# A change to a kernel

A Trainium2 kernel in Tile. Each change is traced through the code before it is run; then its result is given, and at the end why.

## The inputs

From the reference program:

~~~python
D_MODEL = 1024
BATCH = 1
SEQ = 1024
DEPTH = 1
CTX_LEN = 256
GRID_W = 64
GDN_HEADS = 4
GDN_HEAD_DIM = 128
GDN_WIDTH = GDN_HEADS * GDN_HEAD_DIM
CONV_W = 5
CHUNK = 64
ROPE_BASE = 10000.0
NA_HEADS = 8
NA_HEAD_DIM = 64
NA_WIDTH = NA_HEADS * NA_HEAD_DIM
NA_ROWS = 8
NA_COLS = 16
MIX_WIDTH = GDN_WIDTH + NA_WIDTH
IN_COLS = 4 * GDN_WIDTH + 4 * GDN_HEADS + 3 * NA_WIDTH
N_EXPERTS = 16
CAPACITY_FACTOR = 2
D_EXPERT = 1024
EPS = 1e-6
kernel_name = 'hybrid_gdn_natten_ec_dit_block'
_drawn_inputs = setup_inputs
def setup_inputs(seed: int = 0) -> dict:
    key = jax.random.key(seed)
    ks = jax.random.split(key, 20)
    f32 = jnp.float32
    nrm = lambda k, shape, s: jax.random.normal(k, shape, f32) * s
    D = D_MODEL
    dt = jnp.exp(jax.random.uniform(ks[11], (DEPTH, 2, GDN_HEADS), f32, math.log(1e-3), math.log(1e-1)))
    return {
        'x': nrm(ks[0], (BATCH, SEQ, D), 1.0),
        'c': nrm(ks[1], (BATCH, D), 1.0),
        'ctx': nrm(ks[2], (BATCH, CTX_LEN, D), 1.0),
        'c_ctx': nrm(ks[3], (D,), 1.0),
        'w_mod': nrm(ks[4], (DEPTH, D, 6 * D), 0.5 * D ** -0.5),
        'b_mod': nrm(ks[5], (DEPTH, 6 * D), 0.02),
        'norm_mix': 1.0 + nrm(ks[6], (DEPTH, D), 0.1),
        'norm_ffn': 1.0 + nrm(ks[7], (DEPTH, D), 0.1),
        'w_in': nrm(ks[8], (DEPTH, D, IN_COLS), D ** -0.5),
        'conv_qkv': nrm(ks[9], (DEPTH, CONV_W, 3 * GDN_WIDTH), CONV_W ** -0.5),
        'a_log': jnp.log(jax.random.uniform(ks[10], (DEPTH, 2, GDN_HEADS), f32, 1.0, 16.0)),
        'dt_bias': dt + jnp.log(-jnp.expm1(-dt)),
        'gdn_norm': 1.0 + nrm(ks[12], (DEPTH, GDN_HEAD_DIM), 0.1),
        'na_rpb': nrm(ks[13], (DEPTH, NA_HEADS, 2 * NA_ROWS - 1, 2 * NA_COLS - 1), 0.2),
        'w_out': nrm(ks[14], (DEPTH, MIX_WIDTH, D), MIX_WIDTH ** -0.5),
        'w_router': nrm(ks[15], (DEPTH, D, N_EXPERTS), D ** -0.5),
        'w_gate': nrm(ks[16], (DEPTH, N_EXPERTS, D, D_EXPERT), D ** -0.5),
        'w_up': nrm(ks[17], (DEPTH, N_EXPERTS, D, D_EXPERT), D ** -0.5),
        'w_down': nrm(ks[18], (DEPTH, N_EXPERTS, D_EXPERT, D), D_EXPERT ** -0.5),
        'final_norm': 1.0 + nrm(ks[19], (D,), 0.1),
    }
def setup_inputs(seed=0):
    import zlib
    import numpy as np
    out = dict(_drawn_inputs(seed))
    spreads = {}
    factors = {'ctx': 2.694,
     'b_mod': 3.59,
     'norm_ffn': 3.024,
     'a_log': 3.766,
     'gdn_norm': 4.137,
     'na_rpb': 8.0}
    for name, (base, spread) in spreads.items():
        noise = np.random.default_rng([zlib.crc32(name.encode()), seed]).standard_normal(out[name].shape)
        drawn = base * np.exp(spread * noise) if base else spread * noise
        out[name] = __import__('jax').numpy.asarray(drawn.astype(out[name].dtype))
    for name, factor in factors.items():
        out[name] = (out[name] * factor).astype(out[name].dtype)
    return out
~~~

## The kernel

This version passes the check below. Parts that the changes do not touch are left out, as marked.

~~~python
import math
from contextlib import ExitStack, nullcontext
import concourse.bass as bass
import concourse.tile as tile
from concourse import mybir
FT = mybir.dt.float32
FR = mybir.dt.float32r
BF = mybir.dt.bfloat16
I32 = mybir.dt.int32
U32 = mybir.dt.uint32
AF = mybir.ActivationFunctionType
OP = mybir.AluOpType
AX = mybir.AxisListType
PSUM = bass.MemoryType.PSUM
DRAM = bass.MemoryType.DRAM
D = 1024
# ... lines 17 to 19 left out
KD = 8
GH = 4
NH = 8
W = 64
NE = 16
CAP = 128
EPS = 1e-6
NEG = -1.0e30
def bc(ap, n):
    return ap.to_broadcast([ap.shape[0], n])
class Kern:
    def __init__(self, tc, a, out, dbg=None, upto=99):
# ... lines 32 to 34 left out
        self.es = ExitStack()
        self.tail = self.last_ix = None
    def dump(self, name, ap):
        if name in self.dbg:
            self.nc.sync.dma_start(self.dbg[name], ap)
    def split(self, hi, lo, src):
        self.nc.scalar.activation(hi, src, AF.Copy)
        self.nc.vector.tensor_tensor(lo, src, hi, op=OP.subtract)
    def weight(self, pool, src, n, tag, bufs=2):
        nc = self.nc
        w = pool.tile([128, KD, n], FT, name=tag + "f", tag=tag + "f", bufs=1)
        nc.sync.dma_start(w, src)
        hi = pool.tile([128, KD, n], FR, name=tag + "h", tag=tag + "h", bufs=bufs)
        lo = pool.tile([128, KD, n], FR, name=tag + "l", tag=tag + "l", bufs=bufs)
        nc.scalar.activation(hi, w, AF.Copy)
        nc.gpsimd.tensor_tensor(lo, w, hi, op=OP.subtract)
# ... lines 51 to 56 left out
    def behind(self, f):
        if self.tail is None:
# ... lines 59 to 64 left out
    def run(self):
        tc, nc = self.tc, self.nc
        es = self.es
        self.pool = lambda name, **kw: tc.tile_pool(name=name, bufs=1, reuse_waits="tile", **kw)
        self.cons = es.enter_context(tc.tile_pool(name="cons", bufs=1))
        self.dram = es.enter_context(tc.tile_pool(name="dram", bufs=1, space=DRAM))
# ... lines 71 to 77 left out
        self.kTd = d([10, 128, GH * 128], FT, name="kTd")
        self.qTd = d([8, 128, GH * 128], FT, name="qTd")
        self.knd = d([10, 128, GH * 128], FT, name="knd")
        self.vnd = d([10, 128, GH * 128], FT, name="vnd")
        self.sgd = d([GH, 128, T], FT, name="sgd")
        self.attd = d([2, 8, 128, GH * 128], FT, name="attd")
        self.Ttd = d([2, 10, 128, GH * 128], FT, name="Ttd")
# ... lines 85 to 87 left out
        hpool = self.pool("hT")
        self.hp = hpool.__enter__()
        self.hTh = self.hp.tile([128, KD, TA], FR, name="hTh")
        self.hTl = self.hp.tile([128, KD, TA], FR, name="hTl")
        gwpool = self.pool("gw")
        self.gw = gwpool.__enter__()
        mpool = self.pool("mrp")
        self.mp = mpool.__enter__()
        mps = self.pool("mrps", space=PSUM)
        self.mps = mps.__enter__()
        self.stage_in()
        gpool, self.es_na, self.es_mo, self.es_mix = ExitStack(), ExitStack(), ExitStack(), ExitStack()
        self.gp = gpool.enter_context(self.pool("gdn", side="right"))
        self.stage_gdn_proj()
        mps.__exit__(None, None, None)
        mpool.__exit__(None, None, None)
# ... lines 104 to 110 stand in the diff
            self.top()
            self.stage_moe()
            wpool.__exit__(None, None, None)
        self.es_mo.close()
        self.es_mix.close()
        gpool.close()
        es.close()
    def consts(self):
        nc, c = self.nc, self.cons
        self.ident = c.tile([128, 128], FT, name="ident")
        nc.gpsimd.memset(self.ident, 1.0)
        nc.gpsimd.affine_select(self.ident, self.ident, pattern=[[-1, 128]], compare_op=OP.is_equal,
                                fill=0.0, base=0, channel_multiplier=1)
        self.mhalf = c.tile([128, 32], FT, name="mhalf")
        nc.gpsimd.memset(self.mhalf, -0.5)
        self.st32 = c.tile([128, KD, 32], FT, name="st32")
        nc.gpsimd.memset(self.st32, 0.0)
        self.cs = c.tile([128, KD], FT, name="cs")
        self.one = c.tile([128, 128], FT, name="one")
        nc.gpsimd.memset(self.one, 1.0)
        self.sel = c.tile([128, 2], FT, name="sel")
        s4 = c.tile([128, 2, 4], FT, name="s4")
        nc.gpsimd.memset(s4, 1.0)
        nc.gpsimd.affine_select(s4, s4, pattern=[[-1, 2], [-32, 4]], compare_op=OP.is_equal, fill=0.0,
                                base=0, channel_multiplier=1)
        nc.vector.tensor_reduce(self.sel, s4, axis=AX.X, op=OP.add)
        self.osc = c.tile([128, 8, GH], FT, name="osc")
    def stage_in(self):
        tc, nc, a = self.tc, self.nc, self.a
        hh, hl = self.hTh, self.hTl
        with ExitStack() as st:
            p = st.enter_context(self.pool("modp"))
            ps = st.enter_context(self.pool("modps", space=PSUM))
            cc = p.tile([128, 2, KD], FT, name="cc")
            nc.scalar.dma_start(cc[:, 0], a["c_t"])
            nc.scalar.dma_start(cc[:, 1], a["cc_t"])
            bm = p.tile([128, 6 * KD], FT, name="bm")
            nc.scalar.dma_start(bm, a["b_mod_t"])
            nm = p.tile([128, KD], FT, name="nm")
            nc.scalar.dma_start(nm, a["norm_mix_t"])
            for i in range(2):
                nc.scalar.activation(self.st32[:, :, i], cc[:, i], AF.Silu)
            nc.vector.tensor_copy(self.cs, self.st32[:, :, 0])
            aff = p.tile([128, 2, 2, KD], FT, name="aff")
            msd = ps.tile([128, 2, KD, 2], FT, name="msd")
            for half in range(2):
                ks = slice(4 * half, 4 * half + 4)
                for seg in (1, 0):
                    c0 = seg * D + half * 512
                    acc = self.mps.tile([128, 512], FT, name="macc", bufs=1)
                    for kk in range(2):
                        w = self.mp.tile([128, 4, 512], FT, name="wmr", bufs=3)
                        nc.sync.dma_start(w, a["w_mod"][kk * 512:kk * 512 + 512, c0:c0 + 512].rearrange(
                            "(k p) n -> p k n", p=128))
                        for g in range(4):
                            nc.tensor.matmul(acc[32 * g:32 * g + 32], self.st32[:, 4 * kk + g], w[:, g],
                                             start=kk == 0, stop=kk == 1, tile_position=(0, 32 * g))
                    m = p.tile([128, 512], FT, name="mrow", bufs=2)
                    nc.scalar.activation(m, acc, AF.Copy)
                    for j in range(4):
                        nc.tensor.matmul(msd[:, seg, 4 * half + j], m[:, j * 128:(j + 1) * 128], self.sel, start=True,
                                         stop=True)
                for i in range(2):
                    nc.vector.tensor_tensor(aff[:, 0, i, ks], msd[:, 1, ks, i], bm[:, KD + 4 * half:KD + 4 * half + 4],
                                            op=OP.add)
                    nc.vector.scalar_tensor_tensor(aff[:, 0, i, ks], aff[:, 0, i, ks], 1.0, nm[:, ks], op0=OP.add,
                                                   op1=OP.mult)
                    nc.vector.tensor_tensor(aff[:, 1, i, ks], msd[:, 0, ks, i], bm[:, ks], op=OP.add)
            xts, vl, vh = [], p.tile([128, KD, 528], FR, name="vl"), p.tile([128, KD, 528], FR, name="vh")
            for i in range(10):
# ... lines 181 to 186 left out
                if i == 0:
                    for k in range(KD):
# ... lines 189 to 191 left out
            def front(i):
# ... lines 193 to 200 left out
                for q in range(2):
                    tp = ps.tile([128, 4, 128], FT, name="xtp", bufs=2)
                    hx = p.tile([128, 4, 128], FT, name="hx", bufs=2)
                    for j in range(4):
                        k = 4 * q + j
                        nc.tensor.transpose(tp[:, j], xt[:, k * 128:(k + 1) * 128], self.ident)
                    for j in range(4):
                        k = 4 * q + j
                        sc, sh = aff[:, 0, s, k:k + 1], aff[:, 1, s, k:k + 1]
                        if q == 0:
                            nc.scalar.activation(hx[:, j], tp[:, j], AF.Identity, scale=sc, bias=sh)
                        else:
                            nc.vector.tensor_scalar(hx[:, j], tp[:, j], sc, sh, op0=OP.mult, op1=OP.add)
                    ks = slice(4 * q, 4 * q + 4)
                    self.split(hh[:, ks, sl], hl[:, ks, sl], hx)
            def values(i):
# ... lines 217 to 219 left out
                for j in range(2):
                    acc = ps.tile([128, 512], FT, name="vproj", bufs=4)
                    js = slice(j * 264, j * 264 + 264)
                    for k in range(KD):
                        self.mm3(acc[:, :264], hh[:, k, sl], hl[:, k, sl], vh[:, k, js], vl[:, k, js], k == 0,
                                 k == KD - 1)
                    nc.scalar.activation(nv[:, j * 256:j * 256 + 256], acc[:, :256], AF.Copy)
                    nc.vector.tensor_copy(ab[:, j], acc[:, 256:264])
# ... lines 228 to 238 left out
    def mod_row(self, j):
# ... lines 240 to 243 left out
        acc = p.tile([128, 512], FT, name="mac", bufs=1)
        for kk in range(2):
            w = p.tile([128, 4, 512], FT, name="wmr", bufs=3)
            nc.sync.dma_start(w, self.a["w_mod"][kk * 512:kk * 512 + 512, c0:c0 + 512].rearrange(
                "(k p) n -> p k n", p=128))
            for g in range(4):
                k = 4 * kk + g
# ... lines 251 to 259 left out
    def na_proj(self, p, ps, pr, t):
# ... lines 261 to 263 left out
        for (c0, n), acc in zip(lens, outs):
# ... lines 265 to 274 left out
    def gate(self, p, ps, h):
        nc = self.nc
        accs = self.project(ps, self.a["w_gdn"][12 + h], self.LAT, "proj", 3)
        for half in range(2):
            sg = p.tile([128, 512], FT, name="pst", bufs=3)
# ... lines 280 to 282 left out
    def project(self, ps, src, lens, tag, bufs):
        wh, wl = self.weight(self.gw, src, 128, "gw")
        outs = []
        for c0, n in lens:
            acc = ps.tile([128, 512], FT, name=tag, bufs=bufs)
# ... lines 288 to 299 left out
    def stage_gdn_proj(self):
# ... lines 301 to 306 left out
        with ExitStack() as st:
# ... lines 308 to 328 left out
            def head(kind, h):
                gi = 4 * kind + h
                outs = self.project(ps, a["w_gdn"][gi], self.LAT if kind == 0 else self.LAT + ((T, TC),), "gproj", 4)
                for c0, n, accs in ((0, T, outs[:2]), (T, TC, outs[2:])):
# ... lines 333 to 358 left out
                    def keys(tp, n0, m):
                        kn = p.tile([128, 4, 128], FT, name="kst", bufs=3)
                        nc.scalar.activation(kn[:, :m], tp[:, :m], AF.Copy)
                        nc.sync.dma_start(self.knd[n0:n0 + m, :, h * 128:h * 128 + 128].rearrange("n p d -> p n d"),
                                          kn[:, :m])
                        norms(kn, n0, m, self.ssk)
# ... lines 365 to 368 left out
                    def values(tp, n0, m):
                        vn = p.tile([128, 4, 128], FT, name="kst", bufs=3)
                        for j in range(m):
                            nc.scalar.activation(vn[:, j], tp[:, j], AF.Copy, scale=nk[:, n0 + j, h:h + 1])
                        nc.sync.dma_start(self.vnd[n0:n0 + m, :, h * 128:h * 128 + 128].rearrange("n p d -> p n d"),
                                          vn[:, :m])
# ... lines 375 to 381 left out
            nc.scalar.activation(flat(nk), flat(self.ssk), AF.Sqrt, bias=eps)
# ... lines 383 to 393 left out
            self.dump("qT", self.qTd)
            self.dump("kT", self.kTd)
            self.dump("ssk", flat(self.ssk))
            self.dump("osc", flat(self.osc))
            self.dump("vnd", self.vnd)
            self.dump("knd", self.knd)
    def decays(self, p, ps):
# ... lines 401 to 404 left out
        nc.sync.dma_start(ad[:, 0], a["a_log"].to_broadcast([128, 8]))
        nc.sync.dma_start(ad[:, 1], a["dt_bias"].to_broadcast([128, 8]))
# ... lines 407 to 412 left out
        nc.scalar.activation(t, t, AF.Exp, scale=-1.0)
        nc.scalar.activation(t, t, AF.Ln, bias=1.0)
        nc.vector.scalar_tensor_tensor(t, z, 0.0, t, op0=OP.max, op1=OP.add)
        ea = p.tile([128, 8], FT, name="ea")
        nc.scalar.activation(ea, ad[:, 0], AF.Exp)
# ... lines 418 to 426 left out
        nc.gpsimd.affine_select(tri[:, 0], tri[:, 0], pattern=[[1, 128]], compare_op=OP.is_ge, fill=0.0, base=0,
                                channel_multiplier=-1)
        nc.gpsimd.affine_select(tri[:, 1], tri[:, 1], pattern=[[-1, 128]], compare_op=OP.is_ge, fill=0.0, base=0,
                                channel_multiplier=1)
        acc = ps.tile([128, 512], FT, name="A", bufs=4)
        for d in range(2):
            nc.tensor.matmul(acc[:, d * 40:d * 40 + 40], tri[:, d], g[:, d], start=True, stop=True)
        nc.tensor.matmul(acc[:, 80:160], self.one, g.rearrange("p d n h -> p (d n h)"), start=True, stop=True)
        dec = gp.tile([128, 6, 2, 10, GH], FT, name="dec")
        gc, lb, neg, egl, kds, eg = (dec[:, i] for i in range(6))
        flat = lambda x: x.rearrange("p d n h -> p (d n h)")
        nc.vector.tensor_copy(flat(gc), acc[:, 0:80])
        lnb = t[:, 1].rearrange("p n (d h) -> p n d h", d=2)
        for d in range(2):
            nc.vector.scalar_tensor_tensor(lb[:, d], lnb[:, :, d], -1.0, lk, op0=OP.mult, op1=OP.subtract)
        nc.vector.tensor_tensor(flat(kds), acc[:, 80:160], flat(gc), op=OP.subtract)
        nc.vector.tensor_tensor(flat(kds), flat(kds), flat(lb), op=OP.add)
        nc.scalar.activation(flat(egl), acc[:, 80:160], AF.Exp)
# ... lines 445 to 529 stand in the diff
            k = (j + 4) % 8
            for f in range(2):
                fs = slice(f * 512, f * 512 + 512)
                wof = self.wo.tile([128, 512], FT, name="wof")
                nc.sync.dma_start(wof, a["w_out"][k * 128:(k + 1) * 128, fs])
                self.split(self.woh[:, k, fs], self.wol[:, k, fs], wof)
            next(blocks, None)
        for _ in blocks:
            pass
        self.dump("yna", self.yna)
        es.close()
    def prep(self, n):
        nc, p, ps = self.nc, self.p, self.ps
        lat = n < 8
        flat = lambda t: t.rearrange("p h j -> p (h j)")
        kT = p.tile([128, GH, 128], FT, name="kT", bufs=2)
        nc.sync.dma_start(flat(kT), self.kTd[n])
        if lat:
            qT = p.tile([128, GH, 128], FT, name="qT", bufs=2)
            nc.sync.dma_start(flat(qT), self.qTd[n])
        E = []
# ... lines 551 to 564 stand in the diff
            nc.tensor.matmul(kk[:, h], kT[:, h], kT[:, h], start=True, stop=True)
        M = p.tile([128, GH, 128], FT, name="M", bufs=10)
        nc.gpsimd.tensor_tensor(M, E[0], E[1], op=OP.add)
        nc.vector.tensor_tensor(M, M, kk, op=OP.mult)
        if lat:
            qq = ps.tile([128, GH, 128], FT, name="A", bufs=4)
            for h in range(GH):
                nc.tensor.matmul(qq[:, h], kT[:, h], qT[:, h], start=True, stop=True)
            for d in range(2):
                nc.vector.tensor_tensor(E[d], E[d], qq, op=OP.mult)
                nc.sync.dma_start(self.attd[d, n], E[d].rearrange("p h j -> p (h j)"))
        self.U[n] = M
    def invert(self, chunks, hooks):
        nc, p = self.nc, self.p
        blk = lambda name: p.tile([128, 32, 32], FT, name=name, tag="inv", bufs=9)
        Dg = blk("Dg")
        nc.gpsimd.memset(Dg, 0.0)
        for ci, n in enumerate(chunks):
            M = self.U[n]
            for b in range(4):
                r = slice(32 * b, 32 * b + 32)
                nc.vector.tensor_copy(Dg[r, 4 * ci:4 * ci + 4], M[r, :, r])
        L = blk("Lb")
        nc.vector.transpose(L.rearrange("p i j -> p (i j)"), Dg.rearrange("p u i -> p i u"))
        X = [blk(f"X{d}") for d in range(2)]
        for d in range(2):
            nc.gpsimd.memset(X[d], 0.0)
            nc.gpsimd.memset(X[d].rearrange("p i j -> p (i j)")[:, 0:1024:33], 1.0)
        for s in range(31):
            for d in range(2):
                if d == 0:
                    j, rows, cols = s, slice(s + 1, 32), slice(0, s + 1)
                else:
                    j, rows, cols = 31 - s, slice(0, 31 - s), slice(31 - s, 32)
                nr, ncol = 31 - s, s + 1
                tmp = p.tile([128, 256], FT, name=f"xtmp{d}", bufs=1)
                eng = nc.gpsimd if d and s % 2 else nc.vector
                tv = tmp[:, :nr * ncol].rearrange("p (r c) -> p r c", c=ncol)
                eng.tensor_tensor(tv, L[:, rows, j:j + 1].to_broadcast([128, nr, ncol]),
                                        X[d][:, j:j + 1, cols].to_broadcast([128, nr, ncol]), op=OP.mult)
                eng.tensor_tensor(X[d][:, rows, cols], X[d][:, rows, cols], tv, op=OP.subtract)
            for f in hooks.get(s, ()):
                f()
        out = {}
        for d in range(2):
            xn, xt = blk(f"XN{d}"), blk(f"XT{d}")
            nc.vector.transpose(xn.rearrange("p u c -> p c u"), X[d].rearrange("p i c -> p c i"))
            nc.vector.transpose(xt.rearrange("p u i -> p i u"), X[d])
            out["N", d], out["T", d] = xn, xt
        return out
    def merge(self, n, X, ci):
        nc, p, ps = self.nc, self.p, self.ps
        P, Q = self.mg[2 * (self.Tsi % 2):2 * (self.Tsi % 2) + 2]
        M = self.U[n]
        us = slice(4 * ci, 4 * ci + 4)
        Tt = self.Ts[2 * (self.Tsi % 2):2 * (self.Tsi % 2) + 2]
        self.Tsi += 1
# ... lines 622 to 628 left out
        def neg(dst, src):
            nc.scalar.activation(dst, src, AF.Copy, scale=-1.0)
        def negv(dst, src):
            nc.vector.tensor_scalar(dst, src, -1.0, None, op0=OP.mult)
# ... lines 633 to 635 left out
        for b in range(4):
            r = B[b]
            copy(P[r, :, r], X["N", b % 2][r, us])
            nc.scalar.activation(Q[r, :, r], X["T", 1 - b % 2][r, us], AF.Copy)
            for d in range(2):
                nc.gpsimd.tensor_scalar(Tt[d][r, :, r], X["T", d][r, us], 1.0, 0.0, op0=OP.mult, op1=OP.add)
        v = mm4(M, P)
        V = p.tile([128, GH, 128], FT, name="V", bufs=2)
        nc.scalar.activation(V, v, AF.Copy)
# ... lines 645 to 668 left out
    def na_blocks(self):
# ... lines 670 to 672 left out
        def load(pr):
            Q, KK = [], []
            bias = p.tile([128, 2560], FT, name="bias", bufs=2)
# ... lines 676 to 688 left out
        for pr in range(4):
# ... lines 690 to 710 left out
    def na_scores(self, p, ps, b, Q, KK, bias):
# ... lines 712 to 717 left out
        S = ps.tile([128, 1536], FT, name="S", bufs=1)
        P = []
        def products():
            for i in range(2):
                lat = S[:, 512 - n:512] if i == 0 else S[:, 1024:1024 + n]
                con = S[:, 512:768] if i == 0 else S[:, 768:1024]
# ... lines 724 to 728 left out
        for i in range(2):
            pt = p.tile([128, 640], FT, name="P", bufs=8)
            s0, b0 = (512 - n, bo) if i == 0 else (768, bo + n)
            nc.vector.tensor_tensor_reduce(pt[:, :n + TC], S[:, s0:s0 + n + TC], bias[:, b0:b0 + n + TC], 1.0, NEG,
# ... lines 733 to 735 left out
        for i in range(2):
            nc.scalar.activation(P[i][:, :n + TC], P[i][:, :n + TC], AF.Exp, bias=sm[:, i, 0:1],
# ... lines 738 to 742 left out
    def na_turn(self, p, ps, pr, b, yT, P):
# ... lines 744 to 748 left out
        for c0 in range(0, 2 * nch, 4):
            part = chunks[c0:c0 + 4]
            tp = ps.tile([128, 4, 128], FT, name="tp", bufs=self.tpb)
            self.behind(lambda: [nc.tensor.transpose(tp[:, g], P[i][:, j * 128:(j + 1) * 128], self.ident)
                                 for g, (i, j) in enumerate(part)][-1])
            for i in range(2):
                js = [(g, j) for g, (h, j) in enumerate(part) if h == i]
                if js:
                    (g0, j0), m = js[0], len(js)
                    dst = PT[i][:, j0 * 128:(j0 + m) * 128]
                    nc.scalar.activation(dst, tp[:, g0:g0 + m].rearrange("p g t -> p (g t)"), AF.Copy)
        return pr, b, yT, PT
    def na_values(self, p, ps, nav, pr, b, yT, PT):
# ... lines 762 to 765 left out
        def products():
            for i in range(2):
                h = 2 * pr + i
                for j in range(nch):
                    kb = j if i == 0 else (j - 2) % nch
                    vb = lo + kb if kb < nb else 8 + kb - nb
# ... lines 772 to 777 left out
        nc.scalar.activation(yg, y.rearrange("p (r c) -> p r c", c=8), AF.Copy)
        if b == 7 and pr < 3:
            nc.sync.dma_start(self.yna[pr], yT)
        self.yl = yT
    def scan(self, p, ps, d, n, first, last):
        nc = self.nc
        dec = self.dec
        S = self.S.get(d)
        def get(name, src):
# ... lines 787 to 835 stand in the diff
            nc.vector.tensor_tensor(q1, q1, pa, op=OP.add)
            nc.sync.dma_start(self.od[d, n], q1.rearrange("p h e -> p (h e)"))
    def row(self, pool, src, name):
        t = pool.tile([128, D], FT, name=name)
        self.nc.sync.dma_start(t, src.to_broadcast([128, D]))
        return t
    def rms(self, pool, x, sq):
# ... lines 843 to 848 left out
    def stage_mix_out(self):
        tc, nc, a = self.tc, self.nc, self.a
        tk = self.tk
        self.afN = tk.tile([128, 8, NE], FT, name="afN")
        cand = [tk.tile([128, 64], FT, name=f"cand{j}") for j in range(2)]
        done = [tk.tile([128, 128], FT, name=f"done{j}") for j in range(2)]
# ... lines 855 to 857 left out
        def place(n, at):
            g, t = (n // 2, n % 2) if n < 6 else (n - 3, 0)
            for h in range(2):
                nc.scalar.activation(rows(cand[g % 2], 64 * t + 32 * h), at[:, 64 * h:64 * h + 64], AF.Copy,
                                     scale=1.0 if (n > 0) == (h > 0) else -1.0)
        def sorted_rows(x, r):
            for d in (64, 32, 16, 8, 4, 2, 1):
                y = tk.tile([128, 128], FT, name="bit", bufs=6)[0:r]
                pair = lambda t: t.rearrange("p (n two d) -> p n two d", two=2, d=d)
                for i, op in enumerate((OP.max, OP.min)):
# ... lines 868 to 870 left out
        def ranked_halves(g, nt):
            r = 64 * nt - 16
            src, dst = cand[g % 2][0:r], done[g % 2][0:r]
            for i in range(8):
                s8 = slice(i * 8, i * 8 + 8)
                nc.vector.max(dst[:, s8], src)
                if i < 7:
                    nc.vector.match_replace(src, dst[:, s8], src, -2.0)
        def ranked_tiles(g, nt):
            dst = done[g % 2]
            for t in range(nt):
                nc.scalar.activation(rows(dst, 64 * t)[:, 64:128], rows(dst, 64 * t + 32)[:, 0:64], AF.Copy, scale=-1.0)
            y = sorted_rows(dst[0:64 * nt - 48], 64 * nt - 48)
            return [rows(y, 64 * t) for t in range(nt)]
        def best_of(best, new):
            up = tk.tile([NE, 128], FT, name="up", bufs=2)
            nc.scalar.activation(up, new, AF.Copy, scale=-1.0)
            x = tk.tile([128, 128], FT, name="bit", bufs=6)[0:NE]
# ... lines 889 to 895 stand in the diff
            nc.sync.dma_start(gn, a["gdn_norm_t"])
            ys, yos, xts, x1s, hTs, lgs, chain = {}, {}, {}, {}, {}, {}, []
            def mixed(n):
                sl = slice(n * 128, n * 128 + 128)
                o = p.tile([128, 2, GH, 128], FT, name="of", bufs=2)
                nc.sync.dma_start(o.rearrange("p d h e -> p d (h e)"), self.od[:, n].rearrange("d p e -> p d e"))
                sg = p.tile([128, GH, 128], FT, name="sgt", bufs=2)
                nc.sync.dma_start(sg, self.sgd[:, :, sl].rearrange("h p t -> p h t"))
# ... lines 904 to 918 left out
                for h in range(GH):
                    nc.scalar.activation(ov[:, h], ov[:, h], AF.Copy, scale=r[:, h:h + 1])
                yh = p.tile([128, KD, 128], FR, name="yh", bufs=2)
                yl = p.tile([128, KD, 128], FR, name="yl", bufs=2)
                for ks, y in ((slice(4, 7), yn), (slice(7, 8), self.yl[:, sl])):
                    nc.scalar.activation(yh[:, ks], y, AF.Copy)
                    (nc.vector if n < 4 else nc.gpsimd).tensor_tensor(yl[:, ks], y, yh[:, ks], op=OP.subtract)
                ys[n] = yh, yl, ov, sg
            def gated(n):
                yh, yl, ov, sg = ys[n]
                tp = ps.tile([128, GH, 128], FT, name="otp", bufs=1)
                self.behind(lambda: [nc.tensor.transpose(tp[:, h], ov[:, h], self.ident) for h in range(GH)][-1])
                nc.vector.scalar_tensor_tensor(sg, tp, gn, sg, op0=OP.mult, op1=OP.mult)
                self.split(yh[:, 0:4], yl[:, 0:4], sg)
# ... lines 933 to 940 left out
            def residual(n):
# ... lines 942 to 959 left out
                else:
                    if n < 4:
                        nc.vector.scalar_tensor_tensor(h, x1, r1, a2, op0=OP.mult, op1=OP.mult)
                    else:
                        nc.scalar.activation(h, x1, AF.Copy, scale=r1)
# ... lines 965 to 967 left out
            def transposed(n):
                hTs[n] = p.tile([128, KD, 128], FT, name="h2T", bufs=2)
                tp = [ps.tile([128, 4, 128], FT, name="htp", bufs=2) for q in range(2)]
                self.behind(lambda: [nc.tensor.transpose(tp[k // 4][:, k % 4], x1s[n][:, k * 128:(k + 1) * 128],
                                                         self.ident) for k in range(KD)][-1])
                for q in range(2):
                    nc.scalar.activation(hTs[n][:, 4 * q:4 * q + 4], tp[q], AF.Copy)
# ... lines 975 to 1045 left out
        self.dump("h2", self.h2d)
        self.dump("x1", self.x1d)
    def top(self):
        tc, nc, tk = self.tc, self.nc, self.tk
        C, L = self.best
        with self.pool("tops", space=PSUM) as ps:
            acc = ps.tile([128, 4, 128], FT, name="tacc")
            ones = tk.tile([128, 128], BF, name="ones")
            nc.gpsimd.memset(ones, 1.0)
            tri = tk.tile([128, 128], BF, name="tritk")
            nc.gpsimd.affine_select(tri, ones, pattern=[[1, 128]], compare_op=OP.is_ge, fill=0.0, base=0,
                                    channel_multiplier=-1)
            self.iota = tk.tile([128, 128], FT, name="iota")
            nc.gpsimd.iota(self.iota, pattern=[[1, 128]], base=0, channel_multiplier=0,
                           allow_small_or_imprecise_dtypes=True)
            self.iotb = tk.tile([128, 128], BF, name="iotb")
            nc.vector.tensor_copy(self.iotb, self.iota)
            self.ones = ones
            thr = tk.tile([NE, 1], FT, name="thr")
            nc.vector.scalar_tensor_tensor(L, L, -1.0, C, op0=OP.mult, op1=OP.max)
            nc.vector.tensor_reduce(thr, L, axis=AX.X, op=OP.min)
            dg = tk.tile([NE, NE], FT, name="dg")
            nc.vector.tensor_scalar(dg, self.ident[:NE, :NE], thr, None, op0=OP.mult)
            nc.tensor.matmul(acc[:, 0, 0:NE], self.one[:NE], dg, start=True, stop=True)
            ew = lambda x: x.rearrange("p (n e) -> p n e", n=8)
            wide = lambda x: x.rearrange("p (o e) -> p o e", o=1).to_broadcast([128, 8, NE])
            m = [tk.tile([128, 128], BF, name=f"tm{j}") for j in range(4)]
            gt, eq, sel, le = m
            tb = tk.tile([128, NE], FT, name="tb")
            nc.vector.tensor_copy(tb, acc[:, 0, 0:NE])
            nc.vector.tensor_tensor(ew(gt), self.afN, wide(tb), op=OP.is_gt)
            nc.vector.tensor_tensor(ew(eq), self.afN, wide(tb), op=OP.is_equal)
            def prefix(o, x):
                nc.tensor.matmul(o, tri, x, start=True, stop=False)
                for j in range(7):
                    src = x[:, j * NE:j * NE + NE].rearrange("p (o e) -> p o e", o=1).to_broadcast([128, 7 - j, NE])
                    nc.tensor.matmul(o[:, (j + 1) * NE:], ones, src, start=False, stop=j == 6)
            nc.tensor.matmul(acc[:, 1], ones, gt, start=True, stop=True)
            prefix(acc[:, 2], eq)
            need = tk.tile([128, NE], FT, name="need")
            nc.vector.tensor_reduce(need, acc[:, 1].rearrange("p (n e) -> p e n", n=8), axis=AX.X, op=OP.add)
            nc.vector.tensor_scalar(need, need, -1.0, float(CAP), op0=OP.mult, op1=OP.add)
            nc.vector.tensor_tensor(ew(le), ew(acc[:, 2]), wide(need), op=OP.is_le)
            nc.vector.tensor_tensor(le, le, eq, op=OP.mult)
            nc.vector.tensor_tensor(sel, le, gt, op=OP.add)
            prefix(acc[:, 3], sel)
            self.cnt = tk.tile([128, 8, NE], BF, name="cnt")
            nc.vector.tensor_copy(self.cnt, ew(acc[:, 3]))
    def stage_moe(self):
# ... lines 1095 to 1102 stand in the diff
            self.seq_no = 0
            def raw():
                i = self.seq_no % (NA + NB)
                self.seq_no += 1
                if i < NA:
                    return self.wp.tile([128, 2, D], FT, name="wf", bufs=NA)
                return pw.tile([128, 2, D], FT, name="wg", bufs=NB)
            def piece(name, e, q):
# ... lines 1111 to 1114 left out
                for j in range(2):
                    h = p.tile([128, D], FR, name="wh", bufs=NS)
                    l = p.tile([128, D], FR, name="wl", bufs=NS)
                    if early:
                        nc.scalar.activation(h, w[:, j], AF.Copy)
                        nc.gpsimd.tensor_tensor(l, w[:, j], h, op=OP.subtract)
# ... lines 1121 to 1124 left out
            def transposed(x):
                xh = p.tile([128, KD, 128], FR, name="xh", bufs=3)
                xl = p.tile([128, KD, 128], FR, name="xl", bufs=3)
                for q in range(2):
                    tp = ps.tile([128, 4, 128], FT, name="tp", bufs=2)
                    self.behind(lambda: [nc.tensor.transpose(tp[:, j], x[:, (4 * q + j) * 128:(4 * q + j + 1) * 128],
                                                             self.ident) for j in range(4)][-1])
                    self.split(xh[:, 4 * q:4 * q + 4], xl[:, 4 * q:4 * q + 4], tp)
                return xh, xl
            def step(o, xh, xl, q, hl, f):
                fs = slice(f * 512, f * 512 + 512)
                self.behind(lambda: [self.mm3(o[:, fs], xh[:, 2 * q + j], xl[:, 2 * q + j], hl[j][0][:, fs],
                                              hl[j][1][:, fs], 2 * q + j == 0, 2 * q + j == KD - 1)
# ... lines 1138 to 1147 left out
            def tokens(e):
                mk = p.tile([128, 8, 128], BF, name="mk", bufs=2)
                cnt = self.cnt[:, :, e:e + 1].to_broadcast([128, 8, 128])
                io = self.iotb.rearrange("p (o s) -> p o s", o=1).to_broadcast([128, 8, 128])
# ... lines 1152 to 1164 left out
            def scaled(e, ye, pd, fs, eng):
                nc.scalar.activation(ye[:, fs], pd[:, fs], AF.Copy, scale=gvs[e])
# ... lines 1167 to 1174 left out
            def hidden(pg, pu):
                hid = p.tile([128, D], FT, name="hid", bufs=1)
                nc.scalar.activation(hid, pg, AF.Silu)
# ... lines 1178 to 1243 left out
def na_bias(rpb):
# ... lines 1245 to 1250 left out
    for b, c0, n in ((1, 0, 24), (0, 0, 16), (7, 48, 16)):
        q = 8 * b + np.arange(8)
        k = (c0 + np.arange(n)).reshape(-1, 1, 8)
        cs = np.clip(q - 8, 0, 48)[:, None, None, None]
# ... lines 1255 to 1303 left out
def kernel(**inputs):
# ... lines 1305 to 1309 left out
    arrays, args = {}, {}
    for name, v in a.items():
        arrays[f"in_{name}_dram"] = v
        args[name] = nc.dram_tensor(f"in_{name}_dram", v.shape, mybir.dt.from_np(v.dtype), kind="ExternalInput").ap()
# ... lines 1314 to 1318 left out
~~~

## The check

Each version is built for the chip and then run in the instruction-level simulator with its race detector on. The run must end, and the outputs must be finite and agree with the reference within bounds. A version can fail by a data race, a semaphore race, a deadlock, NaN or inf, wrong values, a read of memory that it has not written, or a refusal by the build. The simulator fills memory that was never written with NaN and refuses most reads of bytes that still belong to an earlier tile. Tile gives a tile its slot at its first write; tiles of one tag take their slots in the order in which the code first writes them, while other ready work may be reordered; a deadlock over slots is found when the kernel is built.

## Change 1, to the kernel above

~~~diff
--- before.py
+++ after.py
@@ -104,7 +104,7 @@
         if self.upto >= 2:
             self.stage_core(gpool, gwpool, hpool)
         if self.upto >= 4:
-            wpool = self.pool("moew")
+            wpool = self.pool("moew", side="right")
             self.wp = wpool.__enter__()
             self.stage_mix_out()
             self.es_mo.close()
@@ -445,85 +445,89 @@
         nc.scalar.activation(flat(kds), flat(kds), AF.Exp)
         nc.scalar.activation(flat(eg), flat(gc), AF.Exp)
         nc.vector.tensor_scalar(flat(neg), flat(eg), -1.0, None, op0=OP.mult)
-        self.dec = dict(gc=gc, lb=lb, neg=neg, egl=egl, kds=kds, eg=eg)
+        self.dec = dec
     def stage_core(self, gpool, gwpool, hpool):
         tc, nc, a = self.tc, self.nc, self.a
-        st = ExitStack()
+        ct, st, sc = ExitStack(), ExitStack(), ExitStack()
+        self.p = ct.enter_context(self.pool("core", side="right"))
+        self.ps = ct.enter_context(self.pool("coreps", space=PSUM))
         pj = st.enter_context(self.pool("prj"))
         pps = st.enter_context(self.pool("prps", space=PSUM))
-        work = [(self.gate, h) for h in range(GH)] + [(self.na_proj, pr, t) for pr in range(4) for t in range(2)]
-        def more(j=-1):
+        work = [(self.na_proj, pr, t) for pr in range(4) for t in range(2)] + [(self.gate, h) for h in range(GH)]
+        def more():
             if work:
-                f, *args = work.pop(j)
+                f, *args = work.pop(0)
                 f(pj, pps, *args)
-        gate = lambda: more(0)
-        with ExitStack() as ct:
-            self.p = ct.enter_context(self.pool("core", side="right"))
-            self.ps = ct.enter_context(self.pool("coreps", space=PSUM))
-            self.decays(self.p, self.ps)
-            self.mg = [self.p.tile([128, GH, 128], FT, name=f"mg{j}") for j in range(4)]
-            self.Ts = [self.p.tile([128, GH, 128], FT, name=f"Ts{j}") for j in range(4)]
-            for x in self.mg + self.Ts:
-                nc.gpsimd.memset(x, 0.0)
-            self.Tsi = 0
-            self.U = {}
-            b0, b1 = (8, 9, 0, 7, 1), (6, 2, 5, 3, 4)
-            prep = lambda n: lambda: self.prep(n)
+        self.decays(self.p, self.ps)
+        self.past = self.p.tile([128, 2, 128], FT, name="past")
+        nc.gpsimd.memset(self.past, 0.0)
+        for d, sg in enumerate((1, -1)):
+            nc.gpsimd.affine_select(self.past[:, d], self.past[:, d], pattern=[[sg, 128]], compare_op=OP.is_ge,
+                                    fill=NEG, base=0, channel_multiplier=-sg)
+        self.mg = [self.p.tile([128, GH, 128], FT, name=f"mg{j}") for j in range(4)]
+        self.Ts = [self.p.tile([128, GH, 128], FT, name=f"Ts{j}") for j in range(4)]
+        for x in self.mg + self.Ts:
+            nc.gpsimd.memset(x, 0.0)
+        self.Tsi = 0
+        self.U = {}
+        b0, b1 = (8, 9, 0, 7, 1), (6, 2, 5, 3, 4)
+        prep = lambda n: lambda: self.prep(n)
+        more()
+        for i, n in enumerate(b0):
+            self.prep(n)
+            if i == 2:
+                more()
+        hooks = {5: [prep(6)], 10: [prep(2)], 15: [prep(5)], 20: [prep(3)], 25: [prep(4)]}
+        for s in (2, 7, 12, 18, 23):
+            hooks[s] = hooks.get(s, []) + [more]
+        X = self.invert(b0, hooks)
+        merge = lambda X, n, i: lambda: self.merge(n, X, i)
+        hooks = {3 + 6 * i: [merge(X, n, i)] for i, n in enumerate(b0)}
+        for s in (1, 7, 13, 19, 25):
+            hooks[s] = hooks.get(s, []) + [more]
+        X = self.invert(b1, hooks)
+        while work:
             more()
-            for i, n in enumerate(b0):
-                self.prep(n)
-                if i == 2:
-                    more()
-            X = self.invert(b0, {2: [gate], 5: [prep(6)], 10: [prep(2)], 12: [gate], 15: [prep(5)], 20: [prep(3)],
-                                 25: [prep(4)]})
-            merge = lambda X, n, i: lambda: self.merge(n, X, i)
-            hooks = {3 + 6 * i: [merge(X, n, i)] for i, n in enumerate(b0)}
-            for s in (4, 16):
-                hooks[s] = hooks.get(s, []) + [gate]
-            X = self.invert(b1, hooks)
-            for i, n in enumerate(b1):
-                self.merge(n, X, i)
-                if i in (0, 2):
-                    more()
-            self.dump("Ttd", self.Ttd)
-            self.dump("attd", self.attd)
-        q = gpool.enter_context(self.pool("scan", side="right"))
-        sps = gpool.enter_context(self.pool("scps", space=PSUM, side="right"))
-        self.S = {}
+        st.close()
+        gwpool.__exit__(None, None, None)
+        hpool.__exit__(None, None, None)
+        q = sc.enter_context(self.pool("scan"))
+        sps = sc.enter_context(self.pool("scps", space=PSUM, side="right"))
+        dec = q.tile([128, 4, 2, 10, GH], FT, name="dec")
+        nc.gpsimd.tensor_copy(dec, self.dec[:, 2:6])
+        self.dec = dec
+        self.S, self.kept = {}, {}
         order = ((8, 9, 0, 1, 2, 3, 4, 5, 6, 7), (9, 8, 7, 6, 5, 4, 3, 2, 1, 0))
         def scan(i):
             for d in range(2):
                 self.scan(q, sps, d, order[d][i], i == 0, i == 9)
-        i = 0
-        while work:
+        for i, n in enumerate(b1):
             scan(i)
-            more()
-            i += 1
-        st.close()
-        gwpool.__exit__(None, None, None)
-        hpool.__exit__(None, None, None)
+            self.merge(n, X, i)
+        self.dump("Ttd", self.Ttd)
+        self.dump("attd", self.attd)
+        ct.close()
+        gpool.close()
         es = self.es_na
-        self.np = es.enter_context(self.pool("nap"))
+        self.np = es.enter_context(self.pool("nap", side="right"))
         nps = ExitStack()
         self.nps = nps.enter_context(self.pool("naps", space=PSUM))
         self.tpb = 2
         blocks = self.na_blocks()
-        next(blocks)
-        for j in range(i, 10):
+        for j in range(5, 10):
             scan(j)
-            if j > 5:
-                next(blocks)
+            next(blocks)
         self.dump("od", self.od)
         self.dump("sgd", self.sgd)
-        gpool.close()
+        sc.close()
         nps.close()
         self.nps = es.enter_context(self.pool("naps2", space=PSUM))
         self.tpb = 5
-        self.tk = self.es_mix.enter_context(self.pool("top", side="right"))
-        self.wo = self.es_mo.enter_context(self.pool("wout", side="right"))
+        self.tk = self.es_mix.enter_context(self.pool("top"))
+        self.wo = self.es_mo.enter_context(self.pool("wout"))
         self.woh = self.wo.tile([128, KD, D], FR, name="woh")
         self.wol = self.wo.tile([128, KD, D], FR, name="wol")
-        self.yt = self.es_mo.enter_context(self.pool("yt", side="right"))
+        self.yt = self.es_mo.enter_context(self.pool("yt"))
         for _ in range(8):
             next(blocks, None)
         for j in range(8):
@@ -551,14 +555,12 @@
         for d in range(2):
             row = ps.tile([128, GH, 128], FT, name="A", bufs=4)
             for h in range(GH):
-                nc.tensor.transpose(row[:, h], bc(self.dec["gc"][:, d, n, h:h + 1], 128), self.ident)
+                nc.tensor.transpose(row[:, h], bc(self.dec[:, 0, d, n, h:h + 1], 128), self.ident)
             e = p.tile([128, GH, 128], FT, name="E", bufs=4)
             for h in range(GH):
-                nc.scalar.activation(e[:, h], row[:, h], AF.Relu, scale=-1.0, bias=self.dec["gc"][:, d, n, h:h + 1])
-                nc.scalar.activation(e[:, h], e[:, h], AF.Exp, scale=-1.0, bias=self.dec["lb"][:, d, n, h:h + 1])
-            sg = 1 if d == 0 else -1
-            nc.gpsimd.affine_select(e, e, pattern=[[0, GH], [sg, 128]], compare_op=OP.is_ge, fill=0.0, base=0,
-                                    channel_multiplier=-sg)
+                nc.vector.scalar_tensor_tensor(e[:, h], row[:, h], self.dec[:, 0, d, n, h:h + 1], self.past[:, d],
+                                               op0=OP.subtract, op1=OP.min)
+                nc.scalar.activation(e[:, h], e[:, h], AF.Exp, bias=self.dec[:, 1, d, n, h:h + 1])
             E.append(e)
         kk = ps.tile([128, GH, 128], FT, name="A", bufs=4)
         for h in range(GH):
@@ -787,49 +789,59 @@
             t = p.tile([128, GH, 128], FT, name=name, bufs=4)
             nc.sync.dma_start(t.rearrange("p h j -> p (h j)"), src)
             return t
+        def both(name, src):
+            t = self.kept.pop((name, n), None)
+            if t is None:
+                t = get(name, src)
+                if n in (2, 3, 4, 5, 8, 9):
+                    self.kept[name, n] = t
+            return t
         def bank(tag):
             return ps.tile([128, GH, 128], FT, name=tag, bufs=1)
-        v = get("vn", self.vnd[n])
+        v = both("vn", self.vnd[n])
         Tt = get("Tt", self.Ttd[d, n])
         R = v
         if not first:
-            kT = get("kT", self.kTd[n])
+            kT = both("kT", self.kTd[n])
             pk = bank(f"chain{d}")
             for h in range(GH):
                 nc.tensor.matmul(pk[:, h], kT[:, h], S[:, h], start=True, stop=True)
             R = p.tile([128, GH, 128], FT, name="R", bufs=2)
             for h in range(GH):
-                nc.vector.scalar_tensor_tensor(R[:, h], pk[:, h], dec["neg"][:, d, n, h:h + 1], v[:, h],
+                nc.vector.scalar_tensor_tensor(R[:, h], pk[:, h], dec[:, 0, d, n, h:h + 1], v[:, h],
                                                op0=OP.mult, op1=OP.add)
         py = bank(f"chain{d}")
         for h in range(GH):
             nc.tensor.matmul(py[:, h], Tt[:, h], R[:, h], start=True, stop=True)
-        y = p.tile([128, GH, 128], FT, name="ysc", bufs=2)
-        nc.scalar.activation(y, py, AF.Copy)
+        if n < 8:
+            y = p.tile([128, GH, 128], FT, name="ysc", bufs=2)
+            nc.scalar.activation(y, py, AF.Copy)
         if not last:
-            kd = get("kd", self.knd[n])
-            kb = dec["kds"][:, d, n].rearrange("p (h o) -> p h o", o=1).to_broadcast([128, GH, 128])
-            nc.gpsimd.tensor_tensor(kd, kd, kb, op=OP.mult)
+            kn = both("kn", self.knd[n])
+            if first:
+                R = p.tile([128, GH, 128], FT, name="R", bufs=2)
+            kb = dec[:, 2, d, n].rearrange("p (h o) -> p h o", o=1).to_broadcast([128, GH, 128])
+            nc.vector.tensor_tensor(R, py, kb, op=OP.mult)
             pS = bank(f"chain{d}")
             for h in range(GH):
-                nc.tensor.matmul(pS[:, h], kd[:, h], y[:, h], start=True, stop=True)
+                nc.tensor.matmul(pS[:, h], kn[:, h], R[:, h], start=True, stop=True)
             Sn = p.tile([128, GH, 128], FT, name=f"S{d}", bufs=2)
             if first:
                 nc.vector.tensor_copy(Sn, pS)
             else:
                 for h in range(GH):
-                    nc.vector.scalar_tensor_tensor(Sn[:, h], S[:, h], dec["egl"][:, d, n, h:h + 1], pS[:, h],
+                    nc.vector.scalar_tensor_tensor(Sn[:, h], S[:, h], dec[:, 1, d, n, h:h + 1], pS[:, h],
                                                    op0=OP.mult, op1=OP.add)
             self.S[d] = Sn
         if n < 8:
             at = get("at", self.attd[d, n])
-            qT = get("qT", self.qTd[n])
+            qT = both("qT", self.qTd[n])
             pq = bank("out")
             for h in range(GH):
                 nc.tensor.matmul(pq[:, h], qT[:, h], S[:, h], start=True, stop=True)
             q1 = p.tile([128, GH, 128], FT, name="q1", bufs=2)
             for h in range(GH):
-                nc.scalar.activation(q1[:, h], pq[:, h], AF.Copy, scale=dec["eg"][:, d, n, h:h + 1])
+                nc.scalar.activation(q1[:, h], pq[:, h], AF.Copy, scale=dec[:, 3, d, n, h:h + 1])
             pa = bank("out")
             for h in range(GH):
                 nc.tensor.matmul(pa[:, h], at[:, h], y[:, h], start=True, stop=True)
@@ -889,7 +901,7 @@
             nc.vector.tensor_tensor(x, best, up, op=OP.max)
             return sorted_rows(x, NE)
         with ExitStack() as st:
-            p = st.enter_context(self.pool("mop", side="right"))
+            p = st.enter_context(self.pool("mop"))
             ps = st.enter_context(self.pool("mops", space=PSUM))
             wh, wl = self.woh, self.wol
             gn = p.tile([128, 1], FT, name="gn")
@@ -1095,8 +1107,8 @@
         tc, nc, a, tk = self.tc, self.nc, self.a, self.tk
         NA, NB, NS = 6, 5, 5
         with ExitStack() as st:
-            pw = st.enter_context(self.pool("moew2", side="right"))
-            p = st.enter_context(self.pool("moe", side="right"))
+            pw = st.enter_context(self.pool("moew2"))
+            p = st.enter_context(self.pool("moe"))
             ps = st.enter_context(self.pool("moeps", space=PSUM))
             gt2 = self.row(p, self.modrow[3:4], "gt2")
             idx, xs = {}, {}
~~~

### Trace

1. Hunks in order.
 - `run`: `moew` moves to the right side.
 - `decays`: `self.dec` becomes the [128,6,2,10,GH] tile instead of a dict.
 - `stage_core`: `core`/`coreps` now open before `prj`/`prps`. All 12 projections run during the inversions. `past` (1 KiB) is new. `scan` goes left, with a four-row copy of `dec`. The b1 merges interleave with scan steps 0 to 4. `nap` goes right; `top`, `wout` and `yt` go left.
 - `prep`: Relu/Exp/select is replaced by one VectorE subtract-min and one Exp.
 - `scan`: `kept` shares the loads of both directions; `kds` scales the value side, in `R`.
 - `stage_mix_out`, `stage_moe`: `mop`, `moew2` and `moe` go left.

2. `moew` and pool nesting. Is any pool closed under a live one on its side?
 - Right starts as gdn, core. Left is cons, hT, gw, prj.
 - `st.close()` pops prj, then gw and hT exit. `scan` then opens left.
 - `ct.close()` pops core and `gpool.close()` pops gdn, so `nap` opens on an empty right side.
 - `sc.close()` pops scan before `top`, `wout`, `yt` open left.
 - `es.close()` pops nap before `moew` opens right.
 - `mop` closes above yt; `es_mo.close()` pops yt and wout; `moew2` and `moe` sit above `top`.
 - Each close takes the top of its side. `self.yl` outlives `nap` if `yT` of pair 3 lies in `yt`; that line is left out, and the point where `yt` opens relative to the blocks is checked in step 5.

3. `self.dec = dec`. The old order `gc, lb, neg, egl, kds, eg` is rows 0 to 5. `prep` uses rows 0 and 1. The copy `nc.gpsimd.tensor_copy(dec, self.dec[:, 2:6])` makes neg, egl, kds, eg rows 0 to 3. `scan` reads 0 for neg, 1 for egl, 2 for kds, 3 for eg, which match. Does any `prep` run after the rebinding? The b0 preps run before the first inversion; 6, 2, 5, 3, 4 run in its hooks at 5, 10, 15, 20, 25. All precede it. The copy is SBUF to SBUF with four free dims (4, 2, 10, 4), within the four pairs of an operand, so GpSimd may take it.

4. Projection count. There are 4·2 + 4 = 12 items. Calls to `more`: one before the loop, one at i = 2, five hooks (2, 7, 12, 18, 23), five hooks (1, 7, 13, 19, 25), so 12. Every hook index is below 31. `while work` finds nothing, and `prj` closes with all of `sgd` and the neighbourhood data issued. Moving na_proj first could matter only if its halves depended on order; its body is left out, and the old code ran them in the opposite order.

5. Neighbourhood blocks. Old code: one `next`, then one for each of j = 6, 7, 8, 9, so five before scan closes. New code: j = 5 to 9, one each, also five. The tail then proceeds as before, so `yt` still opens before pair 3.

6. Merge against scan. Steps use (8,9), (9,8), (0,7), (1,6), (2,5), (3,4), and so on. The hooks at 3, 9, 15, 21, 27 merge 8, 9, 0, 7, 1 during the second inversion, so steps 0 to 2 have their `Ttd`. Chunk 6 is merged after step 0 and read at step 3. Chunks 2 and 5 are merged after steps 1 and 2 and read at step 4. Chunks 3 and 4 follow steps 3 and 4 and are read at step 5. Every `Ttd` row is written in code before its read, and Tile tracks the DRAM tile. `attd` comes from `prep`, earlier still.

7. PSUM while core and scan overlap. `scps` holds chain0, chain1 and out, one 2 KiB bank each: 3. `prps` holds at least `"proj", 3`, and it fitted beside `coreps`, so coreps is at most 5. 5 + 3 = 8 banks fit. `naps` opens after `ct.close()`, beside scps as before.

8. `kept` and the four slots. `vn` first writes: 8, 9, 0, 7, 1, 6, 2, 5, 3, 4, 6, 1, 7, 0.
 - Chunks 8 and 9 are reused at step 1.
 - Step 4 leaves 2 and 5, step 5 leaves 3 and 4: four live tiles in four slots.
 - Step 6 pops 4 and 3, step 7 pops 5 and 2, with no new write between. Step 8's 6 takes a slot freed by one of these four, whose last readers are in steps 6 and 7.
 - `qT` starts at 0, 7 and is otherwise the same. `kn` stops at 6, 1, since the last step skips it.
 - `kT` of 8 and 9 is not loaded at step 0 because `first` holds. At step 1 it is loaded and stored but never popped. Does the stale dictionary entry hold a slot? A release depends on a tile's accessors, and none come after step 1, so no.
 No slot waits on a later tile of its own tag; no cycle appears.

9. `R`. On the first step `R = v`; would the write damage the kept `v`? `if first: R = p.tile(...)` gives a fresh tile. On later steps `nc.vector.tensor_tensor(R, py, kb, op=OP.mult)` overwrites the R that the `py` matmuls read. It reads `py`, so it follows them. It has one PSUM input and one SBUF broadcast, which is legal. Algebra: scaling rows of `kn` or rows of `y` by per-token `kds` gives the same contraction. `kn` stays unscaled, so the other direction may share it.

10. `py` is now read by ScalarE into `y` and by VectorE into `R`. The Trainium skill's PSUM page says two engines on one bank and quadrant collide, reads included. Both readers use the same tile, and Tile serializes same-bank pairs of different engines within a tensor. `pS` in the same one-slot tag waits for both. For n ≥ 8, `y` is not made, and its only other use is under `if n < 8`. Steps 0 and 1 alone have n ≥ 8, so `S` exists where `pq` reads it.

11. `prep` arithmetic. Old: exp(-relu(gc_p - row) + lb), zero outside the mask. New: min(row - gc_p, past), then exp(· + lb). With past 0 this is min(row - gc_p, 0), the same. With -1e30 Exp gives 0. `past` uses pattern `[sg,128]`, multiplier `-sg`, `is_ge`, matching the deleted select. `past` is memset whole before its selects. The scalar is [128,1] and only `row` is PSUM.

12. SBUF with `past` resident, at the core peak.
 - hT: 2·40960 = 81920. gw: 5·4096 = 20480. cons: about 2376.
 - Printed core tags: kT 4096, qT 4096, E 8192, M 20480, inv 36864, xtmp 2048, mg 8192, Ts 8192, V 4096 = 96256.
 - dec 1920, pst 6144.
 - Subtotal 209096 bytes; `past` brings it to 210120.
 The SBUF page gives about 208 KiB usable, leaving about 2,700 bytes. The temporaries of `decays` (tri, t, z, g, ad, ea), the statistics in gdn and any further tags of merge and na_proj lie largely in left-out lines. Their sum may come near that margin, so the total cannot be formed. This stays the main open risk.

13. Later space. Scan tags are 8 KiB each for vn, Tt, kT, kn, at, qT and 4 KiB each for R, ysc, q1, S0, S1, about 68 KiB as before, with hT freed beneath core. The other phases keep their contents and only swap sides.

14. Weighing. Order, slots, banks, rows and algebra all close. The riskiest new access is the second use of a kept `kn`, closed by `R` taking the scaling and by four slots for four live tiles. A build refusal over the extra 1 KiB is the only fault left possible, and the printed lines do not establish it. The forecast is a pass, with space as the reservation.

Verdict before the run: it passes the check (chance of passing: 66 in 100).

### Result

The version was refused by the build.

~~~text
ValueError: Not enough space for pool "prj" with 6 kb per partition, max_allocated=0 in MemoryType.SB. There was 5.71875 kb per partition left
  Pool allocated at kernel.py:454
  line 1328, in kernel: Kern(tc, args, out).run()
  line 117, in run: es.close()
~~~

## Trying a fix

Step 12 named this risk: `prj` needs 6 KiB (three 2 KiB `pst` tiles) but finds 5.71875 KiB, 288 bytes short. The new 1 KiB float32 `past` exceeds that shortage. Its values are only zero and `NEG`, so bfloat16 halves it and keeps its use.

~~~diff
--- before.py
+++ after.py
@@ -460,5 +460,5 @@
                 f(pj, pps, *args)
         self.decays(self.p, self.ps)
-        self.past = self.p.tile([128, 2, 128], FT, name="past")
+        self.past = self.p.tile([128, 2, 128], BF, name="past")
         nc.gpsimd.memset(self.past, 0.0)
         for d, sg in enumerate((1, -1)):
~~~

The tile shrinks from 1024 to 512 bytes per partition, so `prj` should find 6.21875 KiB for its 6 KiB. Zero is exact in bfloat16, and the rounded `NEG` still drives `Exp` to zero. The subtract-min now mixes a float32 PSUM input with a bfloat16 SBUF input, which is converted on read. A later pool or hidden ordering fault remains possible, since the refusal came before the scan was built. Chance of passing: 77 in 100.

The patched version passed the check.

The run confirms that the narrowed `past` fits and that outputs stay within bounds; it was not run on a chip. The patch cures the fault for the check and adds no order. `past` stays, giving up only the exact `NEG`. Of the forecast, "the refusal came before the scan was built" is false: the message's traceback ends at `es.close()` in `run`, after `stage_core` had issued the scan.

## Why change 1 failed

A pool needs its whole per-partition size among the pools alive with it; the rule comes from the message. Before the change the mask took no memory: `affine_select` worked in place on `e`. `hT`, `gw`, `cons`, `gdn`, `core` and `prj` overlapped then too, and all fitted. Opening core before `prj` decides which pool is named, not the overlap.

On a chip. The build refuses this version, so no program exists and nothing reaches a chip.

The trace in hindsight. Step 12 reached the right peak and stopped: "so the total cannot be formed". Step 14 then forecast a pass. Its 210120 bytes recount correctly, with about 2,700 left of about 208 KiB.

The printed uses allow most of the rest to be sized. Since most of the declarations are left out, this assumes 4-byte elements and a tag of its own for each tile but `tri` in `core` or `gdn`:
- `tri`: 0, as it is named `M` and shares that tag's slots, already counted
- `t`, from `t[:, 1].rearrange("p n (d h) -> p n d h", d=2)`: 640
- `z`, combined elementwise with `t`: 640
- `g`: 320
- `lk` and `ssk`: 160 each
- `ad`: 64, and `ea`: 32

These sum to 2016, most of the about 2,700 left. With the limit of about 208 KiB the message implies about 3,000 bytes outside the trace's sum, so the inference falls about 1,000 short. It was assumed that an unprinted declaration means an unknowable size.

The patched version takes 512 bytes off this peak, more than was missing.

Step 1 is also loose: two of the 12 projections run before the first inversion, as step 4 counts. Step 13's "as before" omits the 1280-byte `dec` copy in scan.

To carry over. When a change adds a resident tile at a phase whose printed total is within a few KiB of the SBUF limit, size the remaining tiles from the slices and operands that use them before calling the total unknowable. Then look for constants, such as a two-valued mask, that a narrower type can hold.
